# A change to a kernel

A Trainium2 kernel in Tile for eight cores. Each change is traced through the code before it is run; then its result is given, and at the end why.

## The inputs

From the reference program:

~~~python
D_MODEL = 1024
BATCH = 1
SEQ = 512
DEPTH = 2
CTX_LEN = 256
GRID_W = 64
HEAD_DIM = 64
N_HEADS_A = (D_MODEL // 2) // HEAD_DIM
N_KV_A = N_HEADS_A // 4
GQA_GROUP = N_HEADS_A // N_KV_A
WINDOW = 128
BLOCK = 128
BAND = BLOCK + 2 * WINDOW
CONV_CH = D_MODEL // 4
CONV_W = 3
DIFF_DIM = 32
N_HEADS_C = (D_MODEL // 4) // (2 * DIFF_DIM)
N_EXPERTS = 16
EXPERT_FF = D_MODEL
CAPACITY_FACTOR = 2
ROPE_THETA = 10000.0
EPS = 1e-6
NEG_INF = -1e30
A_Q = N_HEADS_A * HEAD_DIM
A_KV = N_KV_A * HEAD_DIM
C_QK = N_HEADS_C * 2 * DIFF_DIM
C_V = N_HEADS_C * 2 * DIFF_DIM
PROJ_SPLITS = (A_Q, A_KV, A_KV, CONV_CH, CONV_CH, CONV_CH, C_QK, C_QK, C_V)
PROJ_DIM = A_Q + 2 * A_KV + 3 * CONV_CH + 2 * C_QK + C_V
MIX_DIM = A_Q + CONV_CH + C_V
kernel_name = 'hybrid_parallel_heads_ec_moe_dit'
_drawn_inputs = setup_float32
def setup_float32(seed: int = 0) -> dict:
    key = jax.random.key(0)
    ks = jax.random.split(key, 20)
    D = D_MODEL
    f32 = jnp.float32
    def nrm(k, shape, s):
        return jax.random.normal(k, shape, f32) * s
    return {
        'x': nrm(ks[0], (BATCH, SEQ, D), 1.0),
        'c': nrm(ks[1], (BATCH, D), 1.0),
        'ctx': nrm(ks[2], (BATCH, CTX_LEN, D), 1.0),
        'c_ctx': nrm(ks[3], (D,), 1.0),
        'w_ada': nrm(ks[4], (DEPTH, D, 6 * D), 0.5 * D ** -0.5),
        'b_ada': nrm(ks[5], (DEPTH, 6 * D), 0.02),
        'norm1': 1.0 + nrm(ks[6], (DEPTH, D), 0.02),
        'norm2': 1.0 + nrm(ks[7], (DEPTH, D), 0.02),
        'w_in': nrm(ks[8], (DEPTH, D, PROJ_DIM), D ** -0.5),
        'w_out': nrm(ks[9], (DEPTH, MIX_DIM, D), MIX_DIM ** -0.5),
        'attn_sink': nrm(ks[10], (DEPTH, N_HEADS_A), 0.5),
        'conv_w': nrm(ks[11], (DEPTH, CONV_W, CONV_CH), CONV_W ** -0.5),
        'diff_lambda': nrm(ks[12], (DEPTH, 4, DIFF_DIM), 0.1),
        'diff_subln': 1.0 + nrm(ks[13], (DEPTH, 2 * DIFF_DIM), 0.02),
        'router': nrm(ks[14], (DEPTH, D, N_EXPERTS), D ** -0.5),
        'w_gate': nrm(ks[15], (DEPTH, N_EXPERTS, D, EXPERT_FF), D ** -0.5),
        'w_up': nrm(ks[16], (DEPTH, N_EXPERTS, D, EXPERT_FF), D ** -0.5),
        'w_down': nrm(ks[17], (DEPTH, N_EXPERTS, EXPERT_FF, D), EXPERT_FF ** -0.5),
        'norm_final': 1.0 + nrm(ks[18], (D,), 0.02),
    }
def setup_float32(seed=0):
    import zlib
    import numpy as np
    out = dict(_drawn_inputs(seed))
    spreads = {}
    factors = {'norm1': 5.367,
     'norm2': 6.235,
     'attn_sink': 8.0,
     'diff_subln': 190.915,
     'norm_final': 23.819,
     'diff_lambda': 2.739}
    for name, (base, spread) in spreads.items():
        noise = np.random.default_rng([zlib.crc32(name.encode()), seed]).standard_normal(out[name].shape)
        drawn = base * np.exp(spread * noise) if base else spread * noise
        out[name] = __import__('jax').numpy.asarray(drawn.astype(out[name].dtype))
    for name, factor in factors.items():
        out[name] = (out[name] * factor).astype(out[name].dtype)
    return out
def setup_inputs():
    return {k: jnp.asarray(v).astype(jnp.bfloat16) for k, v in setup_float32(0).items()}
~~~

## The kernel

This version passes the check below. Parts that the changes do not touch are left out, as marked.

~~~python
import math
from contextlib import ExitStack
import ml_dtypes
import numpy as np
import concourse.bass as bass
import concourse.tile as tile
from concourse import mybir
F32 = mybir.dt.float32
BF = mybir.dt.bfloat16
I32 = mybir.dt.int32
ALU = mybir.AluOpType
ACT = mybir.ActivationFunctionType
# ... lines 13 to 17 left out
NPBF = ml_dtypes.bfloat16
# ... lines 19 to 52 left out
def _constants():
# ... lines 54 to 81 left out
    selc = np.zeros((128, 14, 128), np.float32)
# ... lines 83 to 96 left out
    return dict(
# ... lines 98 to 102 left out
        selc=selc.reshape(128, 14 * 128).astype(NPBF),
        sel36=sel36.astype(NPBF),
    )
def kernel(tc, ins, outs):
# ... lines 107 to 111 left out
    V, A, PE, mm = nc.vector, nc.scalar, nc.tensor, nc.tensor.matmul
    def bc(ap, shape):
        return ap.to_broadcast(shape)
    with ExitStack() as es:
        es.enter_context(tc.manual_schedule(engines={mybir.EngineType.SP}))
        wp = es.enter_context(tc.sbuf_pool(name="wp", bufs=1))
        sp = es.enter_context(tc.sbuf_pool(name="sp", bufs=1))
        st = es.enter_context(tc.sbuf_pool(name="st", bufs=1))
        pp = es.enter_context(tc.psum_pool(name="pp", bufs=1))
        def ps(name, dt=F32):
            return pp.tile([128, 1024 if dt == F32 else 2048], dt, name=name, tag="ps", bufs=2)
        def pb(name, dt=F32):
            return pp.tile([128, 512 if dt == F32 else 1024], dt, name=name, tag="pb", bufs=4)
        def allgather(name, dst, src, pattern, kind="repeat", sizes=None):
            sizes = sizes or ({"a": 16} if "(b a)" in pattern else None)
            with tc.collective(replica_groups=G8, shared_outs=[dst], sems=1, stream=name) as cc:
                (s,) = cc.sems
                inc = cc.remote_dma_broadcast_einops(dst, src, remote_sem=s, **{kind: pattern}, sizes=sizes)
                return cc.wait_inc(s, inc, acquire=[dst])
        def pe_order():
            return tc.manual_schedule(engines={mybir.EngineType.PE})
        def warm(cnt, src=None):
# ... lines 134 to 139 stand in the diff
                mybir.DependencyInfo(mybir.DependencyClass.Sync, mybir.DependencyReason.DATA),
                reason=why,
            )
        chain, gates = [], {}
        def wload(o, i):
            d = nc.sync.dma_start(out=o, in_=i)
            if len(chain) >= DEPTH:
                after(d, chain[-DEPTH], "bounded weight stream")
            chain.append(d)
# ... lines 149 to 151 left out
        def load_ada(l):
            ts = []
            for h in range(2):
                t = wt(f"ada{l}{h}")[:, 0:3072].rearrange("p (k n) -> p k n", k=4)
# ... lines 156 to 164 left out
        def load_win(l, between=None):
# ... lines 166 to 207 left out
        def load_moe(l, ts, part):
            every = [
                (e, nm, h) for e in range(2)
                for nm, h in (("w_gate", 0), ("w_up", 0), ("w_gate", 1), ("w_up", 1), ("w_down", 0), ("w_down", 1))
            ]
            for e, nm, h in every[part]:
                t = wt(f"{nm}{l}{e}{h}")[:].rearrange("p (k n) -> p k n", k=4)
                for q in range(2):
                    wload(
                        t[:, 2 * q:2 * q + 2],
                        ins[nm][l, e, h * 512 + q * 256:h * 512 + q * 256 + 256, :].rearrange(
                            "(k p) n -> p k n", p=128
                        ),
                    )
                ts[nm, e, h] = t
        bfc = sp.tile([128, 396], BF, name="bfc")
# ... lines 224 to 234 stand in the diff
            (0, ins["b_ada"].rearrange("l (k p) -> (l k) p", p=128)),
            (12, ins["norm1"].rearrange("l (k p) -> (l k) p", p=128)),
            (28, ins["norm2"].rearrange("l (k p) -> (l k) p", p=128)),
            (44, ins["norm_final"].rearrange("(k p) -> k p", p=128)),
            (52, ins["conv_w"].rearrange("l j (k p) -> (l j k) p", p=128)),
        ):
            nc.gpsimd.dma_start(out=vrow[r0:r0 + src.shape[0], :], in_=src)
        nc.gpsimd.dma_start(out=vrow[64:66, 0:64], in_=ins["diff_subln"][:, :])
        nc.gpsimd.dma_start(out=vrow[64:66, 64:128], in_=ins["diff_subln"][:, :])
        sinkb = sp.tile([128, 16], BF, name="sinkb")
        lamb = sp.tile([128, 256], BF, name="lamb")
        nc.gpsimd.dma_start(out=sinkb[:], in_=ins["attn_sink"].rearrange("l h -> (l h)").partition_broadcast(128))
        nc.gpsimd.dma_start(out=lamb[:], in_=ins["diff_lambda"].rearrange("l a d -> (l a d)").partition_broadcast(128))
        epsb = sp.tile([128, 1], F32, name="epsb")
        V.memset(epsb[:], EPS)
        f32c = sp.tile([128, 384 + 64 + 96], F32, name="f32c")
        swA, swC, bd = (f32c[:, i * 128:(i + 1) * 128] for i in range(3))
        iota, ind = f32c[:, 384:448], f32c[0:2, 448:544]
        selc = sp.tile([128, 14, 128], BF, name="selc")
# ... lines 254 to 264 left out
        def load_selc():
            wload(selc[:].rearrange("p a b -> p (a b)"), cst["selc"][:, :])
        win = load_win(0, (load_consts, load_selc))
        wload(maskt[:], cst["mask"][bass.ds(pid, 1), :, :].rearrange("o p f -> (o p) f"))
        k0 = len(chain)
        for l in range(2):
            wload(rout[:, l], ins["router"][l].rearrange("(k p) e -> p k e", p=128))
        gates["wout0"] = chain[k0]
        wout = load_wout(0)
        wload(trib[:], cst["tri"][:, :])
# ... lines 275 to 288 stand in the diff
            return st.tile([128, 8, 96], BF, name="sq", tag="sq")
        def stat(sq, n):
            pss = pb("pss")
            for k in range(8):
                mm(pss[:, 0:n], ones, sq[:, k, 0:n], start=(k == 0), stop=(k == 7))
            return rsqrt(pss[:, 0:n], n, 1.0 / 1024)
        def stat_rows(sq, n):
            pss = pb("psr")
# ... lines 297 to 301 left out
        def scale_feat(dst, src, a_, n, k0, k1, op=ALU.mult):
# ... lines 303 to 311 left out
        def by_r(dst, src, r, a, b):
            V.tensor_tensor(dst[:, a:b], src[:, a:b], bc(r.unsqueeze(1), [128, b - a, 96]), ALU.mult)
        def norm_mod(md, first, sq):
# ... lines 315 to 317 left out
            else:
# ... lines 319 to 322 left out
                warm(10)
            for a, b in HALVES:
                if first:
                    scale_feat(h, h[:, a:b], md["A1"], 96, a, b)
                else:
                    by_r(h, h, r, a, b)
                scale_feat(h, h[:, a:b], md["B1"], 96, a, b, ALU.add)
                split(hh, hl, h, 96, a, b)
            return hh, hl
        def modulation_mm(l, ada):
            pm = pb(f"pm{l}")
            for k in range(8):
                for t in range(6):
                    mm(
                        pm[:, t * 4:t * 4 + 4], ada[k // 4][:, k % 4, t * 128:(t + 1) * 128],
# ... lines 338 to 344 stand in the diff
            V.tensor_tensor(mo[:], mo[:], pmv[:, :, 1], ALU.add)
            md = sp.tile([128, 8, 12], F32, name=f"md{l}")
# ... lines 347 to 354 stand in the diff
                a = sp.tile([128, 8, 2], F32, name=f"modA{l}{i}")
                V.tensor_scalar(a[:], mv[:, i * 8:i * 8 + 8, :], 1.0, None, ALU.add)
                V.tensor_tensor(a[:], a[:], bc(nt[:, l].unsqueeze(2), [128, 8, 2]), ALU.mult)
                Aa.append(a)
            return dict(
                A1=Aa[0], A2=Aa[1],
                B1=mv[:, 0:8, :], g1=mv[:, 16:24, :], B2=mv[:, 24:32, :], g2=mv[:, 40:48, :],
            )
        def router_bias(l, md):
            bh = sp.tile([128, 2, 8, 2], BF, name=f"bh{l}")
            V.tensor_copy(bh[:, 0], md["B2"])
            V.tensor_tensor(bh[:, 1], md["B2"], bh[:, 0], ALU.subtract)
            p1 = pb("pb1")
# ... lines 368 to 370 left out
            bw = sp.tile([2, 16], F32, name=f"bw{l}")
            V.tensor_copy(bw[:], p1[0:2, 0:16])
            p2 = pb("pb2")
            mm(p2[0:96, 0:16], ind, bw[:], start=True, stop=True)
            lb = sp.tile([96, 16], F32, name=f"lb{l}")
            V.tensor_copy(lb[:], p2[0:96, 0:16])
            md["lb"] = lb
# ... lines 378 to 383 stand in the diff
            V.tensor_copy(cT[:], pc0[:, 0:16])
            sg = sp.tile([128, 16], F32, name="sg")
            A.activation(sg[:], cT[:], ACT.Exp, scale=-1.0)
            V.tensor_scalar(sg[:], sg[:], 1.0, None, ALU.add)
            V.reciprocal(sg[:], sg[:])
            V.tensor_tensor(sg[:], sg[:], cT[:], ALU.mult)
            sT = sp.tile([128, 8, 2, 2], BF, name="sT")
# ... lines 391 to 401 stand in the diff
            V.tensor_copy(vT[:], pv_[:, 0:66])
            bT = vT[:, 0:12].rearrange("p (l t) -> p l t", l=2)
            n1T = vT[:, 12:28].rearrange("p (l k) -> p l k", l=2)
            n2T = vT[:, 28:44].rearrange("p (l k) -> p l k", l=2)
# ... lines 406 to 421 stand in the diff
        rowfc = sp.tile([128, 1], F32, name="rowfc")
        def small_rows():
            skv = sinkb[:].rearrange("p (l i h) -> p l i h", l=2, h=2)
            V.tensor_copy(sinkx[0:64], skv[0:64, :, :, 0])
            V.tensor_copy(sinkx[64:128], skv[64:128, :, :, 1])
            skc = sinkb[:, 0:8].rearrange("p (g h) -> p g h", g=2)
            for i in range(4):
                V.tensor_copy(sinkc[32 * i:32 * i + 32], skc[32 * i:32 * i + 32, :, i])
            lm = sp.tile([128, 2, 2, 32], F32, name="lm")
            lbv = lamb[:].rearrange("p (l a b d) -> p l a b d", l=2, a=2, b=2)
            lams = sp.tile([128, 2, 2], F32, name="lams")
            for l in range(2):
                V.tensor_tensor(lm[:, l], lbv[:, l, :, 0, :], lbv[:, l, :, 1, :], ALU.mult)
            V.tensor_reduce(lams[:], lm[:], AX.X, ALU.add)
            A.activation(lams[:], lams[:], ACT.Exp)
            for l in range(2):
                li = 0.8 - 0.6 * math.exp(-0.3 * l)
                V.memset(rowf[0:64, l:l + 1], 1.0)
                V.tensor_tensor(rowf[64:128, l:l + 1], lams[64:128, l, 1:2], lams[64:128, l, 0:1], ALU.subtract)
                V.tensor_scalar(rowf[64:128, l:l + 1], rowf[64:128, l:l + 1], -li, None, ALU.add)
                if l == 0:
                    for i in range(4):
                        s = slice(32 * i, 32 * i + 32)
                        if i % 2 == 0:
                            V.memset(rowfc[s], 1.0)
                        else:
                            V.tensor_tensor(rowfc[s], lams[s, 0, 1:2], lams[s, 0, 0:1], ALU.subtract)
                            V.tensor_scalar(rowfc[s], rowfc[s], -li, None, ALU.add)
        hal = sp.tile([128, 10, 8], F32, name="hal")
        V.memset(hal[:], 0.0)
        SA, SC = 64 ** -0.5, 32 ** -0.5
        def layer(l, md, win, wout, moe, gate_on_v, gate_on_h, mid, sq1):
            last = l == 1
# ... lines 455 to 460 left out
            def proj(o, w, nt=96):
                for k in range(8):
                    mm(o[:, 0:nt], w[:, k], hh[:, k, 0:nt], start=(k == 0), stop=False)
                    mm(o[:, 0:nt], w[:, k], hl[:, k, 0:nt], start=False, stop=(k == 7))
# ... lines 465 to 484 left out
            qf = st.tile([128, 6, 96], F32, name="qf", tag="ht")
            for i in range(2):
                proj(pq[:, 512 + i * 96:608 + i * 96], win[f"qC{i}"], n)
            A.activation(
                qf[:, 4:6, 0:n], pq[:, 512:704].rearrange("p (a b) -> p a b", a=2)[:, :, 0:n], ACT.Copy, scale=SC
            )
            kg = ((0, 1, 0), (1, 3, 2))
            prk = pb("prk")
            swap(prk, kf, kg)
            pvv = pb("pvv")
            for o, m, w in ((0, 128, win["vA"]), (128, 256, win["vC"])):
                for k in range(8):
                    mm(pvv[0:96, o:o + m], hh[:, k, :], w[:, k], start=(k == 0), stop=False)
                    mm(pvv[0:96, o:o + m], hl[:, k, :], w[:, k], start=False, stop=(k == 7))
            rotate(kf, prk, kg)
# ... lines 500 to 509 stand in the diff
                for z in range(2):
                    if i < 2:
                        mm(o, selc[:, 10 + i * 2 + z], k2[:, z, 0], start=(z == 0), stop=(z == 1))
                    else:
                        hd = i - 2
                        mm(o, selc[:, 4 + (hd % 2) * 2 + z], k2[:, z, 1 + hd // 2], start=(z == 0), stop=(z == 1))
            ks = st.tile([128, 6, 96], BF, name="ks", tag="ks")
            A.activation(ks[:, 0:3].rearrange("p a b -> p (a b)"), pks[0][:, 0:288], ACT.Copy)
            ks_done = V.tensor_copy(ks[:, 3:6].rearrange("p a b -> p (a b)"), pks[1][:, 0:288])
            kall = sp.tile([128, 8, 6, 96], BF, name=f"kall{l}", tag="big1")
            allgather(
                "k", kall[:].rearrange("p r t q -> p r (t q)"), ks[:].rearrange("p t q -> p (t q)"),
                "R p f -> S p R f",
            )
            vs = st.tile([96, 2, 384], BF, name="vs", tag="vs")
            after(A.activation(vs[:, 0], pvv[0:96, 0:384], ACT.Copy), ks_done, "keys first")
            V.tensor_tensor(vs[:, 1], pvv[0:96, 0:384], vs[:, 0], ALU.subtract)
            vall = sp.tile([128, 6, 2, 384], BF, name=f"vall{l}", tag="big2")
            vwait = allgather(
                "v", vall[:].rearrange("p b z f -> p b (z f)"), vs[:].rearrange("p z f -> p (z f)"),
                "R (b a) f -> S (R a) b f",
            )
            after(gate_on_v, vwait, "exchange first")
            qx = st.tile([128, 2, 6, 64], BF, name="qx", tag="qx")
            qc = st.tile([128, 2, 6, 32], BF, name="qc", tag="qc")
            def split_q(a, b):
                A.activation(qx[:, 0, a:b], qf[:, a:b, 0:64], ACT.Copy)
                V.tensor_tensor(qx[:, 1, a:b], qf[:, a:b, 0:64], qx[:, 0, a:b], ALU.subtract)
# ... lines 538 to 543 stand in the diff
                qf[:, 0:4, 0:n], pq[:, 0:384].rearrange("p (a b) -> p a b", a=4)[:, :, 0:n], ACT.Copy, scale=SA
            )
            prq = pb("prqC")
# ... lines 547 to 558 stand in the diff
                    for j in range(2):
                        o = (hd % 2) * 256 + z * 128 + j * 64
                        mm(psq[hd // 2][:, o:o + 64], selc[:, (hd % 2) * 2 + j], qx[:, z, 4 + hd // 2, :], start=True, stop=True)
# ... lines 562 to 567 stand in the diff
                    for hl_ in range(2):
                        o = (i % 2) * 256 + z * 128 + hl_ * 64
                        mm(psq[i // 2][:, o:o + 64], selc[:, 8 + hl_], qx[:, z, i, :], start=True, stop=True)
# ... lines 571 to 614 stand in the diff
                nm = st.tile([128, 1], F32, name="nm", tag="nm", bufs=4)
                V.tensor_reduce(nm[:], S[:, 0:ww], AX.X, ALU.max, negate=True)
                P = st.tile([128, 776], BF, name="P", tag="P", bufs=3)
                sm = st.tile([128, 1], F32, name="sm", tag="sm", bufs=4)
                A.activation(P[:, 0:ww], S[:, 0:ww], ACT.Exp, bias=nm[:], accum_out=sm[:])
                V.reciprocal(sm[:], sm[:])
                if rf is None:
                    V.tensor_scalar(P[:, 0:w], P[:, 0:w], sm[:], None, ALU.mult)
                else:
                    V.tensor_scalar(P[:, 0:w], P[:, 0:w], sm[:], rf, ALU.mult, ALU.mult)
                return P
            def flip(P, w):
                pt = pb("pt", BF)
                for b in range(w // 128):
                    PE.transpose(pt[:, b * 128:(b + 1) * 128], P[:, b * 128:(b + 1) * 128], ident)
# ... lines 630 to 632 left out
            def flip_sum(P, w, i2_):
                pt = pb("pt")
# ... lines 635 to 637 left out
                A.activation(PT[:, 0:w // 2], pt[:, 0:w // 2], ACT.Copy)
# ... lines 639 to 645 left out
                            dst, lhs(b0 + i, z), PT[:, i * pitch + c0:i * pitch + c1],
                            start=(i == 0 and z == 0), stop=(i == nbk - 1 and z == 1),
                        )
# ... lines 649 to 654 stand in the diff
                def score():
                    S = ps("S")
                    for z in range(2):
                        mm(S[:, 0:512], qsC[:, h, z, :], kv_[:, 2 + h, 0:4], start=(z == 0), stop=(z == 1))
                    for z in range(2):
                        mm(S[:, 512:768], qsC[:, h, z, :], kv_[:, 2 + h, 4:6], start=(z == 0), stop=(z == 1))
                    return S
                def values(PT):
                    if hp == 0:
                        poC[u] = pb("poC")
# ... lines 665 to 667 left out
                return (
                    score, lambda S: softmax_rows(S, 768, False, rowf[:, l:l + 1]),
                    lambda P: flip_sum(P, 768, i2), values,
                )
            def tile_Cc(u):
                def score():
                    S = pb("Sc")
# ... lines 675 to 693 left out
            def tile_A(i):
                g = i // 2
                def score():
                    S = ps("S")
# ... lines 698 to 714 left out
            def tile_Ac(g):
                def score():
                    S = pb("Sc")
# ... lines 718 to 732 left out
            def diff_norm():
# ... lines 734 to 745 left out
            def conv_out():
                hv = hal[:].rearrange("p r (c j) -> p r c j", c=2)
                for d0, j, off in ((0, 1, 0), (65, 0, 2), (66, 3, 0), (99, 2, 2)):
                    V.tensor_copy(
                        up[:, :, d0:d0 + 1],
# ... lines 751 to 754 left out
                for c in range(2):
                    nc.gpsimd.tensor_scalar(yc[:, c], up[:, c, 0:98], cvT[:, l, 0, c:c + 1], None, ALU.mult)
                    for j in (1, 2):
                        nc.gpsimd.tensor_scalar(yt[:, c], up[:, c, j:j + 98], cvT[:, l, j, c:c + 1], None, ALU.mult)
                        nc.gpsimd.tensor_tensor(yc[:, c], yc[:, c], yt[:, c], ALU.add)
                nc.gpsimd.tensor_tensor(gb[:, :, 0:64], yc[:, :, 0:64], gb[:, :, 0:64], ALU.mult)
                if not last:
                    nc.gpsimd.tensor_tensor(gb[:, :, 64:96], yc[:, :, 66:98], gb[:, :, 64:96], ALU.mult)
# ... lines 763 to 797 stand in the diff
                        out_mm(d, k, False, k == 3 and d == b - 1)
            gt = st.tile([128, 8, 96], F32, name="gt", tag="h")
            xa = st.tile([128, 8, 96], F32, name="xa", tag="xa")
            sq = new_sq()
            hh, hl = new_split()
            plg, pss = pb("plg"), pb("psr")
            for a, b in HALVES:
                pv = pox[:, a * 128:b * 128].rearrange("p (k t) -> p k t", k=4)
                scale_feat(gt, pv, md["g1"], n, a, b)
                V.tensor_tensor(xT[:, a:b, 0:n], xT[:, a:b, 0:n], gt[:, a:b, 0:n], ALU.add)
                square(sq, n, a, b)
                scale_feat(xa, xT[:, a:b], md["A2"], n, a, b)
# ... lines 810 to 816 left out
            r2 = rms_rows(pss, n)
            aff = st.tile([96, 16], F32, name="aff", tag="aff")
            V.scalar_tensor_tensor(aff[0:n], plg[0:n, 0:16], r2, md["lb"][0:n], ALU.mult, ALU.add)
# ... lines 820 to 822 left out
            A.activation(aff[0:n], aff[0:n], ACT.Exp, bias=lgm[0:n], accum_out=lgs[0:n])
            V.reciprocal(lgs[0:n], lgs[0:n])
            aff_done = V.tensor_scalar(aff[0:n], aff[0:n], lgs[0:n], None, ALU.mult)
            affc = sp.tile([128, nb, 2], F32, name=f"affc{l}")
            allgather("affc", affc[:], aff[0:n], "R (b a) (S e) -> S (R a) b e", "rearrange", {"a": 16, "e": 2})
            pht = pb("pht", BF)
# ... lines 829 to 835 stand in the diff
            if gate_on_h is not None:
                after(gate_on_h, hwait, "exchange first")
            apc = st.tile([128, 6, 2, 3], BF, name="apc", tag="apc")
            are = st.tile([128, 6, 2], F32, name="are", tag="are")
# ... lines 840 to 844 left out
            warm(6)
            pat = pb("pat", BF)
            PE.transpose(pat[0:6 * nb, 0:128], apc[:, 0:nb].rearrange("p b e k -> p (b e k)"), ident)
# ... lines 848 to 850 left out
            for e in range(2):
                ar = ps("ar")
                ars.append(ar)
                for b in range(nb):
                    mm(
                        ar[:, b * 128:(b + 1) * 128], bc(sel36[0:6 * nb, b * 2 + e:b * 2 + e + 1], [6 * nb, 128]),
# ... lines 857 to 863 stand in the diff
            def rank_of(e):
                rk = st.tile([128, 6], F32, name="rk", tag="rk", bufs=2)
                pcs = pb("pcs")
                mm(pcs[:, 0:nb], ident, nkb[:, 0:nb], start=True, stop=False)
# ... lines 868 to 895 left out
            ns = 64 if last else 96
            def gather(e):
# ... lines 898 to 917 left out
                if not last:
# ... lines 919 to 921 left out
                    V.tensor_tensor(
                        xs[:, 4:8, 64:96], pcx[:, 4:8], bc(md["B2"][:, 4:8, 1:2], [128, 4, 32]), ALU.add
                    )
                return xs
            acts = [st.tile([128, 8, 96], BF, name="act", tag="P", bufs=3) for _ in range(2)]
            def gate_up(e, xs, fh):
                pg, pu = pb("pg"), pb("pu")
                for f in range(4):
                    fc = (fh * 4 + f) * 128
                    for nm, pt_ in (("w_gate", pg), ("w_up", pu)):
                        for k in range(8):
                            mm(
                                pt_[:, f * 128:f * 128 + ns], moe[nm, e, k // 4][:, k % 4, fc:fc + 128],
                                xs[:, k, 0:ns], start=(k == 0), stop=(k == 7),
                            )
# ... lines 937 to 949 stand in the diff
                    for f in range(8):
                        mm(
                            py[0:ns, 0:512], acts[e][:, f, 0:ns],
                            moe["w_down", e, f // 4][:, f % 4, dh * 512:(dh + 1) * 512],
                            start=(f == 0), stop=(f == 7),
                        )
                    o = slice(dh * 512, dh * 512 + 512)
                    A.activation(YX[64 * e:64 * e + 64, o], py[0:64, 0:512], ACT.Copy)
                    if not last:
# ... lines 959 to 965 stand in the diff
            gate_up(0, xs0, 1)
            gate_up(1, xs1, 0)
            gate_up(1, xs1, 1)
            ox2 = ohx[:].rearrange("p b e s -> p b (e s)")
            oc2 = ohc[:].rearrange("p b e s -> p b (e s)")
            pgt = pb("pgt")
            for b in range(4):
                mm(pgt[:, 0:6], ox2[:, b, :], apv[:, b, :], start=(b == 0), stop=(b == 3))
            if not last:
# ... lines 975 to 977 left out
            for e in range(2):
                V.tensor_reduce(
                    gx[64 * e:64 * e + 64, 0:1], pgt[64 * e:64 * e + 64, 3 * e:3 * e + 3], AX.X, ALU.add
                )
                if not last:
                    V.tensor_reduce(
                        gx[32 * e:32 * e + 32, 1:2], pgt[32 * e:32 * e + 32, 8 + 3 * e:11 + 3 * e], AX.X, ALU.add
                    )
            pw = pb("pw", BF)
            for b in range(4):
                PE.transpose(pw[:, b * 128:(b + 1) * 128], ox2[:, b, :], ident)
            WX = st.tile([128, 512], BF, name="WX", tag="WX")
            V.tensor_scalar(WX[:], pw[:, 0:512], gx[:, 0:1], None, ALU.mult)
            if not last:
                pwc = pb("pwc", BF)
                for b in range(2):
# ... lines 994 to 1004 stand in the diff
                    mm(pc_[:, 0:512], YX[:, k * 128:(k + 1) * 128], WX[:], start=True, stop=True)
                    src = pc_[:, 0:512].rearrange("p (b r a) -> p b r a", b=4, r=8)
                    if k % 2 == 0:
                        A.activation(pdv[:, k - a, 0:4], src, ACT.Identity, scale=md["g2"][:, k, 0:1])
                    else:
                        V.tensor_scalar(pdv[:, k - a, 0:4], src, md["g2"][:, k, 0:1], None, ALU.mult)
                    if not last:
                        pd_ = pb("pd")
                        mm(pd_[:, 0:256], YC[:, k * 128:(k + 1) * 128], WC[:], start=True, stop=True)
                        src = pd_[:, 0:256].rearrange("p (b r a) -> p b r a", b=2, r=8)
                        if k % 2 == 1:
# ... lines 1016 to 1022 stand in the diff
                prcs.append(prc)
# ... lines 1024 to 1035 stand in the diff
            return sqn
        ada1 = load_ada(1)
        k0 = len(chain)
        load_moe(0, moe, slice(11, 12))
# ... lines 1040 to 1047 left out
        def prefetch():
            nxt["md"] = modulation(1, modulation_mm(1, ada1))
        sq1 = layer(0, md0, win, wout, moe, gates["wout0"], gates["late0"], prefetch, None)
        sqf = layer(1, nxt["md"], win1, wout1, moe1, moe1_first, None, lambda: None, sq1)
        t = st.tile([128, 8, 96], F32, name="ft", tag="h")
        fh, fl = new_split()
# ... lines 1054 to 1069 left out
~~~

## The check

Each version is built for the chip and then run in the instruction-level simulator with its race detector on. The run must end, and the outputs must be finite and agree with the reference within bounds. A version can fail by a data race, a semaphore race, a deadlock, NaN or inf, wrong values, a read of memory that it has not written, or a refusal by the build. The simulator fills memory that was never written with NaN and refuses most reads of bytes that still belong to an earlier tile. Tile gives a tile its slot at its first write; tiles of one tag take their slots in the order in which the code first writes them, while other ready work may be reordered; a deadlock over slots is found when the kernel is built.

## Change 1, to the kernel above

~~~diff
--- before.py
+++ after.py
@@ -134,6 +134,12 @@
             w = pb("warm")
             for _ in range(cnt):
                 mm(w[:, 0:512], ident, trib[:] if src is None else src, start=True, stop=True)
+        def nosync(later, earlier, why):
+            tc.add_manual_dep(
+                later.ins, earlier.ins.name,
+                mybir.DependencyInfo(mybir.DependencyClass.NoSync, mybir.DependencyReason.DATA),
+                reason=why,
+            )
         def after(later, earlier, why):
             tc.add_manual_dep(
                 later.ins, earlier.ins.name,
@@ -224,11 +230,13 @@
         nc.sync.dma_start(out=bfc[:], in_=cst["bfc"][:, :])
         ident, ones, i2, i2c, nkb = bfc[:, 0:128], bfc[:, 128:256], bfc[:, 256:320], bfc[:, 320:384], bfc[:, 384:396]
         crow = sp.tile([16, 128], BF, name="crow")
-        nc.scalar.dma_start(out=crow[0:8, :], in_=ins["c"][0].rearrange("(k p) -> k p", p=128))
-        nc.scalar.dma_start(out=crow[8:16, :], in_=ins["c_ctx"].rearrange("(k p) -> k p", p=128))
+        nc.gpsimd.dma_start(out=crow[0:8, :], in_=ins["c"][0].rearrange("(k p) -> k p", p=128))
+        nc.gpsimd.dma_start(out=crow[8:16, :], in_=ins["c_ctx"].rearrange("(k p) -> k p", p=128))
         xin = st.tile([96, 1024], BF, name="xin", tag="ht")
         nc.scalar.dma_start(out=xin[0:64, :], in_=ins["x"][0, :, :])
         nc.scalar.dma_start(out=xin[64:96, :], in_=ins["ctx"][0, :, :])
+        LN, EXP = "natural_log_exp_and_others", "exp_and_others"
+        A.preload_act_table_set(LN)
         ada = load_ada(0)
         vrow = sp.tile([66, 128], BF, name="vrow")
         for r0, src in (
@@ -275,14 +283,17 @@
         wload(sel36[:], cst["sel36"][:, :])
         moe = {}
         load_moe(0, moe, slice(0, 11))
+        table = []
         segs_all = ((0, 64, 0), (64, 96, 1))
         def rsqrt(v, n, scale, np_=128):
             y = st.tile([128, n], F32, name="rsy", tag="rsy", bufs=2)
             t = st.tile([128, n], F32, name="rst", tag="rst", bufs=2)
-            A.activation(t[0:np_], v, ACT.Ln, bias=epsb[0:np_], scale=scale)
+            ln = A.activation(t[0:np_], v, ACT.Ln, bias=epsb[0:np_], scale=scale)
+            if table:
+                nosync(ln, table[-1], "table")
             A.activation(y[0:np_], t[0:np_], ACT.Exp, scale=-0.5)
             return y[0:np_]
-        HALVES = ((0, 4), (4, 8))
+        HALVES, PARTS = ((0, 4), (4, 8)), ((0, 5), (5, 8))
         def square(sq, n, a, b):
             A.activation(sq[:, a:b, 0:n], xT[:, a:b, 0:n], ACT.Square)
         def new_sq():
@@ -338,7 +349,7 @@
                         sT[:, k].rearrange("p z s -> p (z s)"), start=(k == 0 and t == 0), stop=(k == 7 and t == 5),
                     )
             return pm
-        def modulation(l, pm, between=None):
+        def modulation(l, pm):
             pmv = pm[:, 0:24].rearrange("p (t z s) -> p t z s", z=2, s=2)
             mo = sp.tile([128, 6, 2], F32, name=f"mo{l}")
             V.tensor_tensor(mo[:], pmv[:, :, 0], bc(bT[:, l].unsqueeze(2), [128, 6, 2]), ALU.add)
@@ -347,8 +358,6 @@
             w = allgather("mod", md[:], mo[:].rearrange("p t s -> p (t s)"), "R p f -> S p R f")
             if l == 0:
                 after(gates["kk0"], w, "exchange first")
-            if between is not None:
-                between()
             mv = md[:].rearrange("p r (t s) -> p (r t) s", s=2)
             Aa = []
             for i, nt in ((1, n1T), (4, n2T)):
@@ -378,6 +387,14 @@
         with tc.manual_schedule(
             engines={mybir.EngineType.PE, mybir.EngineType.DVE, mybir.EngineType.Activation}
         ):
+            xT = sp.tile([128, 8, 96], F32, name="xT")
+            pxt = pb("pxt", BF)
+            for k in range(8):
+                PE.transpose(pxt[:, k * 96:(k + 1) * 96], xin[:, k * 128:(k + 1) * 128], ident[0:96, 0:96])
+            V.tensor_copy(xT[:].rearrange("p k t -> p (k t)"), pxt[:, 0:768])
+            sq0 = new_sq()
+            for a, b in HALVES:
+                square(sq0, 96, a, b)
             pc0 = pb("pc0", BF)
             PE.transpose(pc0[:, 0:16], crow[:, :], ident[0:16, 0:16])
             cT = sp.tile([128, 16], F32, name="cT")
@@ -391,11 +408,9 @@
             sgv = sg[:].rearrange("p (s k) -> p k s", s=2)
             V.tensor_copy(sT[:, :, 0], sgv)
             V.tensor_tensor(sT[:, :, 1], sgv, sT[:, :, 0], ALU.subtract)
-            xT = sp.tile([128, 8, 96], F32, name="xT")
-            pxt = pb("pxt", BF)
-            for k in range(8):
-                PE.transpose(pxt[:, k * 96:(k + 1) * 96], xin[:, k * 128:(k + 1) * 128], ident[0:96, 0:96])
-            V.tensor_copy(xT[:].rearrange("p k t -> p (k t)"), pxt[:, 0:768])
+            h0 = st.tile([128, 8, 96], F32, name="h", tag="h")
+            r0 = stat(sq0, 96)
+            by_r(h0, xT, r0, 0, 8)
             pv_ = pb("pvec", BF)
             PE.transpose(pv_[:, 0:66], vrow[:, :], ident[0:66, 0:66])
             vT = sp.tile([128, 66], F32, name="vT")
@@ -406,16 +421,9 @@
             nfT = vT[:, 44:52]
             cvT = vT[:, 52:64].rearrange("p (l j k) -> p l j k", l=2, j=3)
             slT = vT[:, 64:66]
-            sq0 = new_sq()
-            for a, b in HALVES:
-                square(sq0, 96, a, b)
-            h0 = st.tile([128, 8, 96], F32, name="h", tag="h")
             pm0 = modulation_mm(0, ada)
-            def first_scale():
-                r0 = stat(sq0, 96)
-                warm(14, ada[0][:, 0, 0:512])
-                by_r(h0, xT, r0, 0, 8)
-            md0 = modulation(0, pm0, first_scale)
+            warm(10, ada[0][:, 0, 0:512])
+            md0 = modulation(0, pm0)
         sinkx = sp.tile([128, 2, 4], BF, name="sinkx")
         sinkc = sp.tile([128, 2], BF, name="sinkc")
         rowf = sp.tile([128, 2], F32, name="rowf")
@@ -500,10 +508,7 @@
             k2 = st.tile([128, 2, 3, 96], BF, name="k2", tag="k2")
             A.activation(k2[:, 0], kf[:], ACT.Copy)
             V.tensor_tensor(k2[:, 1], kf[:], k2[:, 0], ALU.subtract)
-            pcv = ps("pcv")
-            def slot(p, i):
-                o = (i // 5) * 512 + (i % 5) * 96
-                return p[:, o:o + 96]
+            pcv = pb("pcv0"), pb("pcv1")
             pks = pb("pks0"), pb("pks1")
             for i in range(6):
                 o = pks[i // 3][:, (i % 3) * 96:(i % 3) * 96 + 96]
@@ -538,6 +543,9 @@
                 if not last:
                     A.activation(qc[:, 0, a:b], qf[:, a:b, 64:96], ACT.Copy)
                     V.tensor_tensor(qc[:, 1, a:b], qf[:, a:b, 64:96], qc[:, 0, a:b], ALU.subtract)
+            def cproj(i):
+                o = i * 96 if i < 5 else 0
+                proj(pcv[i // 5][:, o:o + 96], win[f"c{i}"], n)
             for h in range(4):
                 proj(pq[:, h * 96:h * 96 + 96], win[f"qA{h}"], n)
             A.activation(
@@ -547,12 +555,12 @@
             swap(prq, qf, ((4, 6, 2),))
             rotate(qf, prq, ((4, 6, 2),))
             split_q(4, 6)
+            cproj(0)
             prq = pb("prqA")
             swap(prq, qf, ((0, 4, 0),))
             rotate(qf, prq, ((0, 4, 0),))
             split_q(0, 4)
-            for i in range(2):
-                proj(slot(pcv, i), win[f"c{i}"], n)
+            cproj(1)
             psq = pb("psqC0"), pb("psqC1")
             for hd in range(4):
                 for z in range(2):
@@ -562,6 +570,7 @@
             qsC = st.tile([128, 4, 2, 128], BF, name="qsC", tag="scr0")
             A.activation(qsC[:, 0:2].rearrange("p a b c -> p (a b c)"), psq[0][:, 0:512], ACT.Copy)
             V.tensor_copy(qsC[:, 2:4].rearrange("p a b c -> p (a b c)"), psq[1][:, 0:512])
+            cproj(2)
             psq = pb("psqA0"), pb("psqA1")
             for i in range(4):
                 for z in range(2):
@@ -571,44 +580,6 @@
             qsA = st.tile([128, 4, 2, 128], BF, name="qsA", tag="scr1")
             A.activation(qsA[:, 0:2].rearrange("p a b c -> p (a b c)"), psq[0][:, 0:512], ACT.Copy)
             V.tensor_copy(qsA[:, 2:4].rearrange("p a b c -> p (a b c)"), psq[1][:, 0:512])
-            for i in range(2, 6):
-                proj(slot(pcv, i), win[f"c{i}"], n)
-            if not last:
-                psq = pb("psqx0"), pb("psqx1")
-                for hd in range(4):
-                    for z in range(2):
-                        for j in range(2):
-                            o = hd * 128 + z * 64 + j * 32
-                            mm(psq[0][:, o:o + 32], selc[:, (hd % 2) * 2 + j], qc[:, z, 4 + hd // 2, :], start=True, stop=True)
-                for g in range(2):
-                    for z in range(2):
-                        for q in range(4):
-                            o = g * 256 + z * 128 + q * 32
-                            mm(psq[1][:, o:o + 32], selc[:, 8 + q % 2], qc[:, z, 2 * g + q // 2, :], start=True, stop=True)
-                qsx = st.tile([128, 1024], BF, name="qsx", tag="vs")
-                A.activation(qsx[:, 0:512], psq[0][:, 0:512], ACT.Copy)
-                V.tensor_copy(qsx[:, 512:1024], psq[1][:, 0:512])
-                qsCc = qsx[:, 0:512].rearrange("p (h z m) -> p h z m", h=4, z=2)
-                qsAc = qsx[:, 512:1024].rearrange("p (g z m) -> p g z m", g=2, z=2)
-            cin = st.tile([128, 2, 96], F32, name="cin", tag="cin")
-            gb = st.tile([128, 2, 96], F32, name="gb", tag="gb")
-            up = st.tile([128, 2, 100], F32, name="up", tag="up")
-            hs = st.tile([128, 2, 4], F32, name="hs", tag="hs")
-            if last:
-                V.memset(up[:], 0.0)
-                V.memset(hs[:], 0.0)
-            A.activation(cin[:, :, 0:n], pcv[:, 0:192].rearrange("p (a b) -> p a b", a=2)[:, :, 0:n], ACT.Copy)
-            A.activation(gb[:, :, 0:n], pcv[:, 192:384].rearrange("p (a b) -> p a b", a=2)[:, :, 0:n], ACT.Copy)
-            for c, o in ((0, 384), (1, 512)):
-                for a, b, d in ((0, 64, 1), (64, 96, 67)):
-                    if a < n:
-                        V.tensor_tensor(up[:, c, d:d + b - a], pcv[:, o + a:o + b], cin[:, c, a:b], ALU.mult)
-            for i, j in ((0, 1), (1, 64), (2, 67), (3, 98)):
-                if not last or i < 2:
-                    V.tensor_copy(hs[:, :, i:i + 1], up[:, :, j:j + 1])
-            allgather("hal", hal[:, 1:9, :], hs[:].rearrange("p c j -> p (c j)"), "R p f -> S p R f")
-            if l == 0:
-                small_rows()
             kv_ = kall[:].rearrange("p r t (b a) -> p t b r a", a=16)
             def softmax_rows(S, w, sink, rf):
                 ww = w + 1 if sink else w
@@ -649,6 +620,47 @@
             yh = st.tile([128, 8, 96], BF, name="yh", tag="yh")
             yl = st.tile([128, 8, 96], BF, name="yl", tag="yl")
             yT = st.tile([128, 2, 96], F32, name="yT", tag="yT")
+            gb = st.tile([128, 2, 96], F32, name="gb", tag="gb")
+            up = st.tile([128, 2, 100], F32, name="up", tag="up")
+            if not last:
+                qsx = st.tile([128, 1024], BF, name="qsx", tag="vs")
+                qsCc = qsx[:, 0:512].rearrange("p (h z m) -> p h z m", h=4, z=2)
+                qsAc = qsx[:, 512:1024].rearrange("p (g z m) -> p g z m", g=2, z=2)
+            def conv_in():
+                for i in range(3, 6):
+                    cproj(i)
+                if not last:
+                    psq = pb("psqx0"), pb("psqx1")
+                    for hd in range(4):
+                        for z in range(2):
+                            for j in range(2):
+                                o = hd * 128 + z * 64 + j * 32
+                                mm(psq[0][:, o:o + 32], selc[:, (hd % 2) * 2 + j], qc[:, z, 4 + hd // 2, :], start=True, stop=True)
+                    for g in range(2):
+                        for z in range(2):
+                            for q in range(4):
+                                o = g * 256 + z * 128 + q * 32
+                                mm(psq[1][:, o:o + 32], selc[:, 8 + q % 2], qc[:, z, 2 * g + q // 2, :], start=True, stop=True)
+                    A.activation(qsx[:, 0:512], psq[0][:, 0:512], ACT.Copy)
+                    V.tensor_copy(qsx[:, 512:1024], psq[1][:, 0:512])
+                cin = st.tile([128, 2, 96], F32, name="cin", tag="cin")
+                hs = st.tile([128, 2, 4], F32, name="hs", tag="hs")
+                if last:
+                    V.memset(up[:], 0.0)
+                    V.memset(hs[:], 0.0)
+                A.activation(cin[:, :, 0:n], pcv[0][:, 0:192].rearrange("p (a b) -> p a b", a=2)[:, :, 0:n], ACT.Copy)
+                A.activation(gb[:, :, 0:n], pcv[0][:, 192:384].rearrange("p (a b) -> p a b", a=2)[:, :, 0:n], ACT.Copy)
+                for c, o in ((0, 384), (1, 0)):
+                    for a, b, d in ((0, 64, 1), (64, 96, 67)):
+                        if a < n:
+                            V.tensor_tensor(up[:, c, d:d + b - a], pcv[c][:, o + a:o + b], cin[:, c, a:b], ALU.mult)
+                for i, j in ((0, 1), (1, 64), (2, 67), (3, 98)):
+                    if not last or i < 2:
+                        V.tensor_copy(hs[:, :, i:i + 1], up[:, :, j:j + 1])
+                allgather("hal", hal[:, 1:9, :], hs[:].rearrange("p c j -> p (c j)"), "R p f -> S p R f")
+                if l == 0:
+                    with tc.issue_after(ks_done.ins):
+                        small_rows()
             poC = {}
             def tile_C(h):
                 u, hp = h // 2, (h % 2) * 64
@@ -763,35 +775,46 @@
                 A.activation(yh[:, 4:6, 0:n], gb[:, :, 0:n], ACT.Copy)
                 V.tensor_tensor(yl[:, 4:6, 0:n], gb[:, :, 0:n], yh[:, 4:6, 0:n], ALU.subtract)
             C, CC, AA, AC = tile_C, tile_Cc, tile_A, tile_Ac
+            pox_ = []
+            def out_mm(d, k, start, stop):
+                if not pox_:
+                    pox_.append(ps("pox"))
+                w = wout[k][:, d * 128:(d + 1) * 128]
+                o = pox_[0][:, d * 128:d * 128 + n]
+                mm(o, w, yh[:, k, 0:n], start=start, stop=False)
+                mm(o, w, yl[:, k, 0:n], start=False, stop=stop)
+            def out_part(ks):
+                for k in ks:
+                    for d in range(8):
+                        out_mm(d, k, k == 4 and d % 4 == 0, False)
             if last:
                 order = [C(0), AA(0), C(1), AA(1), C(2), C(3), AA(2), AA(3)]
-                hooks = {2: conv_out, 7: diff_norm}
+                hooks = {3: conv_out, 6: diff_norm}
             else:
-                order = [C(0), AA(0), C(1), AA(1), C(2), CC(0), C(3), CC(1), AA(2), AC(0), AA(3), AC(1)]
-                hooks = {3: conv_out, 9: diff_norm}
+                order = [C(0), AA(0), C(1), AC(0), C(2), AA(1), CC(0), C(3), CC(1), AC(1), AA(2), AA(3)]
+                hooks = {5: conv_out, 10: diff_norm}
             T = len(order)
             Ss = {t: order[t][0]() for t in range(2)}
             PTs = {}
             for t in range(T):
                 P = order[t][1](Ss.pop(t))
+                if t == 0:
+                    conv_in()
                 if t + 2 < T:
                     Ss[t + 2] = order[t + 2][0]()
+                if t == T - 2:
+                    out_part((4, 5))
+                if t == T - 1:
+                    out_part((0, 1))
                 PTs[t] = order[t][2](P)
                 if t:
                     order[t - 1][3](PTs.pop(t - 1))
                 if t in hooks:
                     hooks[t]()
+            out_part((6, 7))
             order[T - 1][3](PTs.pop(T - 1))
             router_bias(l, md)
-            pox = ps("pox")
-            def out_mm(d, k, start, stop):
-                w = wout[k][:, d * 128:(d + 1) * 128]
-                o = pox[:, d * 128:d * 128 + n]
-                mm(o, w, yh[:, k, 0:n], start=start, stop=False)
-                mm(o, w, yl[:, k, 0:n], start=False, stop=stop)
-            for ki, k in enumerate((4, 5, 6, 7, 0, 1)):
-                for d in range(8):
-                    out_mm(d, k, ki == 0 and d % 4 == 0, False)
+            pox = pox_[0]
             for a, b in HALVES:
                 for k in (2, 3):
                     for d in range(a, b):
@@ -829,7 +852,11 @@
             for k in range(8):
                 PE.transpose(pht[0:n, k * 128:(k + 1) * 128], hh[:, k, 0:n], ident)
             ht = st.tile([96, 1024], BF, name="ht", tag="ht")
-            after(A.activation(ht[0:n, 0:512], pht[0:n, 0:512], ACT.Identity, scale=r2), aff_done, "router first")
+            hta = A.activation(ht[0:n, 0:512], pht[0:n, 0:512], ACT.Identity, scale=r2)
+            after(hta, aff_done, "router first")
+            to_tanh = A.preload_act_table_set(EXP)
+            nosync(to_tanh, hta, "table")
+            tanhs = []
             V.tensor_scalar(ht[0:n, 512:1024], pht[0:n, 512:1024], r2, None, ALU.mult)
             h2 = sp.tile([128, nb, 1024], BF, name=f"h2{l}", tag="big1")
             hwait = allgather("h2", h2[:], ht[0:n, :], "R (b a) c -> S (R a) b c")
@@ -857,7 +884,7 @@
                         apT[0:6 * nb], start=True, stop=True,
                     )
             mid()
-            warm(8)
+            warm(3)
             ohx = st.tile([128, 4, 2, 64], BF, name="ohx", tag="ohx")
             ohc = st.tile([128, 2, 2, 32], BF, name="ohc", tag="ohc")
             blocks = ((0, 4),) if last else ((0, 4), (4, 2))
@@ -937,13 +964,27 @@
                 av = pg[:, 0:512].rearrange("p (f t) -> p f t", f=4)[:, :, 0:ns]
                 uv = pu[:, 0:512].rearrange("p (f t) -> p f t", f=4)[:, :, 0:ns]
                 th = st.tile([128, 4, 96], F32, name="th", tag="PT", bufs=3)
-                A.activation(th[:, :, 0:ns], av, ACT.Exp, scale=-1.0)
-                V.tensor_scalar(th[:, :, 0:ns], th[:, :, 0:ns], 1.0, 3e38, ALU.add, ALU.min)
-                V.reciprocal(th[:, :, 0:ns], th[:, :, 0:ns])
-                V.tensor_tensor(th[:, :, 0:ns], th[:, :, 0:ns], av, ALU.mult)
-                V.tensor_tensor(acts[e][:, fh * 4:fh * 4 + 4, 0:ns], th[:, :, 0:ns], uv, ALU.mult)
+                t_ = A.activation(th[:, :, 0:ns], av, ACT.Tanh, scale=0.5)
+                tanhs.append(t_)
+                nosync(t_, to_tanh, "table")
+                V.scalar_tensor_tensor(th[:, :, 0:ns], th[:, :, 0:ns], 1.0, av, ALU.add, ALU.mult)
+                V.scalar_tensor_tensor(
+                    acts[e][:, fh * 4:fh * 4 + 4, 0:ns], th[:, :, 0:ns], 0.5, uv, ALU.mult, ALU.mult
+                )
             YX = st.tile([128, 1024], BF, name="YX", tag="ht")
             YC = st.tile([64, 1024], BF, name="YC", tag="vs")
+            def down_both():
+                for dh in range(2):
+                    py = ps("py")
+                    for f in range(8):
+                        for e in range(2):
+                            mm(
+                                py[64 * e:64 * e + 64, 0:512], acts[e][:, f, 0:64],
+                                moe["w_down", e, f // 4][:, f % 4, dh * 512:(dh + 1) * 512],
+                                start=(f == 0), stop=(f == 7),
+                            )
+                    A.activation(YX[:, dh * 512:dh * 512 + 256], py[:, 0:256], ACT.Copy)
+                    V.tensor_copy(YX[:, dh * 512 + 256:dh * 512 + 512], py[:, 256:512])
             def down(e):
                 for dh in range(2):
                     py = ps("py")
@@ -959,7 +1000,6 @@
                         V.tensor_copy(YC[32 * e:32 * e + 32, o], py[64:96, 0:512])
             rank_of(0)
             xs0 = gather(0)
-            warm(5)
             rank_of(1)
             gate_up(0, xs0, 0)
             xs1 = gather(1)
@@ -994,11 +1034,18 @@
                     PE.transpose(pwc[0:64, b * 128:(b + 1) * 128], oc2[:, b, :], ident)
                 WC = st.tile([64, 256], BF, name="WC", tag="WC")
                 V.tensor_scalar(WC[:], pwc[0:64, 0:256], gx[0:64, 1:2], None, ALU.mult)
-            down(0)
-            down(1)
+            to_ln = A.preload_act_table_set(LN)
+            for t_ in tanhs:
+                nosync(to_ln, t_, "table")
+            table.append(to_ln)
+            if last:
+                down_both()
+            else:
+                down(0)
+                down(1)
             prcs = []
-            for hf, (a, b) in enumerate(HALVES):
-                psd = sp.tile([128, 8, 4, n], BF, name=f"psd{l}{hf}", tag=("big2", "psd1")[hf])
+            for hf, (a, b) in enumerate(PARTS):
+                psd = sp.tile([128, 8, b - a, n], BF, name=f"psd{l}{hf}", tag=("big2", "psd1")[hf])
                 pdv = psd[:].rearrange("p r k (b a) -> p k b r a", a=16)
                 for k in range(a, b):
                     pc_ = pb("pc")
@@ -1016,7 +1063,7 @@
                             A.activation(pdv[:, k - a, 4:6], src, ACT.Identity, scale=md["g2"][:, k, 1:2])
                         else:
                             V.tensor_scalar(pdv[:, k - a, 4:6], src, md["g2"][:, k, 1:2], None, ALU.mult)
-                prc = sp.tile([128, 8, 4 * n], BF, name=f"prc{l}{hf}", tag=("big1", "prc1")[hf])
+                prc = sp.tile([128, 8, (b - a) * n], BF, name=f"prc{l}{hf}", tag=("big1", "prc1")[hf])
                 allgather(
                     f"comb{hf}", prc[:], psd[:].rearrange("p r k t -> p r (k t)"), "R p S f -> S p R f", "rearrange"
                 )
@@ -1024,12 +1071,12 @@
             warm(8)
             pac = ps("pac")
             sqn = new_sq()
-            for hf, (a, b) in enumerate(HALVES):
-                o = pac[:, hf * 512:hf * 512 + 4 * n]
+            for hf, (a, b) in enumerate(PARTS):
+                o = pac[:, hf * 512:hf * 512 + (b - a) * n]
                 for rr in range(8):
                     mm(o, ident, prcs[hf][:, rr, :], start=(rr == 0), stop=(rr == 7))
                 V.tensor_tensor(
-                    xT[:, a:b, 0:n], xT[:, a:b, 0:n], o.rearrange("p (k t) -> p k t", k=4), ALU.add
+                    xT[:, a:b, 0:n], xT[:, a:b, 0:n], o.rearrange("p (k t) -> p k t", k=b - a), ALU.add
                 )
                 square(sqn, n, a, b)
             region.close()
~~~

### Trace

1. The diff, in order.
 - `nosync` helper: adds edges only.
 - `crow` loads move from the scalar queue to gpsimd. `A.preload_act_table_set(LN)` is added.
 - `table` list; `rsqrt` gains a nosync edge; `PARTS` is ((0,5),(5,8)).
 - `modulation` loses `between`; `xT`, `sq0`, `h0` and `r0` move earlier; `warm(10)` follows `modulation_mm`.
 - `pcv` changes from one `ps` tile to two `pb` tiles; `cproj(i)` replaces `slot`.
 - The conv input, the `psqx` work, `hal` gather and `small_rows()` move into `conv_in()`, called at t == 0 of the tile loop.
 - `out_mm`/`out_part` move into the loop; tile order and hooks change.
 - `to_tanh`, `to_ln`, and the Tanh form of the gate; `down_both` for the last layer.
 - `psd`/`prc`/`pac` use 5 and 3 feature blocks.

2. Prologue. Who writes what `stat(sq0, 96)` reads? `xin` is loaded on the scalar queue, transposed into `pxt`, copied to `xT`, and squared by `square(sq0, 96, a, b)`, all above `r0 = stat(sq0, 96)`. `ones` and `ident` come from `bfc`, `epsb` from `V.memset(epsb[:], EPS)`. `table` is an empty list there, so `if table:` is false. `by_r(h0, xT, r0, 0, 8)` writes all of `h0`. `crow` still has both of its eight-row halves loaded. `warm(10, ada[0][:, 0, 0:512])` reads loaded weights, into a tile that nothing reads. This part closes.

3. `pcv`. Slots i = 0..4 lie at 0, 96, 192, 288, 384 in `pcv[0]`, ending at 480 of 512 fp32. Slot 5 lies at 0 of `pcv[1]`. The readers use 0:192, 192:384, then `((0, 384), (1, 0))` with `pcv[c]`, so c = 0 reads slot 4 and c = 1 reads slot 5. The indices agree. Do the groups in one bank clobber each other? Each `proj` starts with `start=(k == 0)` and runs to its stop before the next one, so a later clear of the bits costs an earlier finished group nothing; the PSUM page of the Trainium skill says that only bits are cleared and not data.

4. `pb` slots in `conv_in`, layer 0. Live: `pcv0`, then `pcv1` at `cproj(5)`, then `psqx0` and `psqx1`: four, and `bufs=4`. The query tiles before them are evacuated by `qsC` and `qsA` copies. No flip and no `poC` has been written before `conv_in`. At t = 0 the two `S` tiles sit in `ps`. The count fits.

5. `conv_in` moves reads and writes in program order. What did the moved block write that something above the call now reads? Its products are `qsx`, `gb`, `up`, `hal`, and, through `small_rows()`, `sinkx`, `sinkc`, `rowf`, `rowfc`. The loop is:
 `P = order[t][1](Ss.pop(t))`
 `if t == 0: conv_in()`.
 Trip t = 0 in layer 0: `order[0]` is `C(0)`, i.e. `tile_C(0)`. Its second element is `lambda S: softmax_rows(S, 768, False, rowf[:, l:l + 1])`, so `rf` is `rowf[:, 0:1]`, not None. `softmax_rows` then takes its else branch and issues `V.tensor_scalar(P[:, 0:w], P[:, 0:w], sm[:], rf, ALU.mult, ALU.mult)`, which reads `rowf[:, 0:1]` on all 128 partitions.

6. Who writes `rowf` before that read? The tile comes from `rowf = sp.tile([128, 2], F32, name="rowf")`, which writes nothing. The printed writers are `V.memset(rowf[0:64, l:l + 1], 1.0)` and the two vector instructions on `rowf[64:128, l:l + 1]`, all inside `small_rows`. The printed call is `if l == 0: with tc.issue_after(ks_done.ins): small_rows()` at the end of `conv_in`. Before the change the call stood above the definition of `softmax_rows`, so it was traced first. Now it is traced after the t = 0 softmax.

7. Could Tile or the edge repair that order? Dependencies are tracked from the order in which instructions are traced: the read of `rowf` comes first, so the later memset is ordered as a write after that read. `tc.issue_after(ks_done.ins)` only puts the small-row instructions behind the `ks_done` copy on its engine; it orders none of them before the softmax multiply. Also, a tile gets its slot at its first write, and at the multiply `rowf` has had none. So the read meets a tile with no written bytes on every schedule. Left-out lines 455 to 460 and 465 to 484 stand in `layer` before the loop, but a further writer of `rowf` there is not shown.

8. Does the same hold for the other products? `sinkx` and `sinkc` belong to the A-side softmaxes, which run from t = 1 on, after `conv_in`; their scores are partly left out. AA(0)'s score is built before the loop, `Ss = {t: order[t][0]() for t in range(2)}`, and whether it reads `sinkx` lies in lines 698 to 714, left out. `qsx` serves `CC` and `AC`; AC(0) is order 3, scored at t = 1, after `conv_in`. `conv_out` is at hook 5 (hook 3 in the last layer). Those close.

9. Output projection. `out_part((4, 5))` at t = T-2 is 10 in layer 0 (conv hook at 5) and 6 in layer 1 (hook 3). `out_part((6, 7))` follows the `diff_norm` hook (10, and 6). `pox` takes the `ps` slot left by `S` number T-2, with `S` number T-1 in the other. The start flags fall at k = 4, d = 0 and d = 4, the first matmul of each bank, an idiom that the Trainium skill's PSUM page gives for groups open at once in one bank.

10. Gate and tables. Tanh(x/2): (th + 1)·av·0.5·uv equals silu(av)·uv. Each `scalar_tensor_tensor` has one PSUM tensor. The ScalarE page lists tanh in `exp_and_others`, and exp and ln in the other set. `to_tanh` follows `hta`, `to_ln` follows the tanhs, and later `Ln` follows `to_ln`: no cycle.

11. `down_both` writes `py` partitions 0:64 and 64:128, different quadrants of one bank, so the interleaved groups keep separate bits. `PARTS`: 5·96 = 480 fits one bank, `k=b - a` agrees with `psd` and `prc`, and `psd00` has 8·5·96·2 = 7680 bytes against 9216 for `vall` in `big2`. These close.

12. Weighing. One certain fault stands: in layer 0's first softmax, `rowf` is read before `small_rows` has been traced, so its bytes were never written. It is met at the first attention tile, before anything built on it. It could surface as NaN downstream, but the unwritten read itself comes first. The forecast is a read of unwritten memory.

Verdict before the run: it reads memory that it has not written, or goes out of bounds (chance of passing: 3 in 100).

### Result

The version read memory that it had not written, or went out of bounds.

~~~text
concourse.bass_interp.WorkerFailure: Worker process crashed during simulation: 1 (exit code 1), 5 (exit code 1), 6 (exit code 1), 8 (exit code 1)
Worker 1 raised RuntimeError: Attempt to read data for sbuf tensor sinkx_332 (id: 53) accessed memory that's uninitialized
(The other workers' errors are in this exception's `raised`, and on stderr.)
~~~

## Trying a fix

Worker 1's message names `sinkx_332`, read while uninitialized; workers 1, 5, 6 and 8 crashed, and only worker 1's error is printed. The writers of `sinkx` are the two copies in `small_rows()`, which the change moved to the end of `conv_in()`. That call follows both `Ss = {t: order[t][0]() for t in range(2)}` and the softmax of t = 0. `AA(0)` is order 1, so its score is traced first; it likely reads the sink column in left-out lines. Step 8 left this reader open. The `rowf` read of steps 5 to 7 is the same slip. A repair must trace `small_rows()` before both. Its old place above `kv_` does so and also covers `sinkc` and `rowfc`; calling it just before the t = 0 softmax would miss the score.

~~~diff
--- before.py
+++ after.py
@@ -581,4 +581,7 @@
             A.activation(qsA[:, 0:2].rearrange("p a b c -> p (a b c)"), psq[0][:, 0:512], ACT.Copy)
             V.tensor_copy(qsA[:, 2:4].rearrange("p a b c -> p (a b c)"), psq[1][:, 0:512])
+            if l == 0:
+                with tc.issue_after(ks_done.ins):
+                    small_rows()
             kv_ = kall[:].rearrange("p r t (b a) -> p t b r a", a=16)
             def softmax_rows(S, w, sink, rf):
@@ -659,7 +662,4 @@
                         V.tensor_copy(hs[:, :, i:i + 1], up[:, :, j:j + 1])
                 allgather("hal", hal[:, 1:9, :], hs[:].rearrange("p c j -> p (c j)"), "R p f -> S p R f")
-                if l == 0:
-                    with tc.issue_after(ks_done.ins):
-                        small_rows()
             poC = {}
             def tile_C(h):
~~~

All four row tiles are now written before the first score and softmax are traced, so each read depends on its writer. The edge to `ks_done` points to an earlier copy, so it closes no cycle, and no tile or byte is added. `conv_in` keeps its new place. The remaining risk is a fault hidden behind the early crash: the split output projection, the interleaved `down_both` groups or the regrouped combine. Their counts and start flags agree, so a pass is likely. Chance of passing: 84 in 100.

The patched version passed the check.

The pass confirms that tracing `small_rows()` before the scores and the t = 0 softmax is enough; the patched version was not run on a chip. It does not show which left-out line read `sinkx`: that `AA(0)`'s score did is likely only, and so is the claim that a call just before the softmax "would miss the score". The patch cures the fault. It gives up only the place of `small_rows()` inside `conv_in()`; the rest of the change stays.

## Why change 1 failed

The deciding rule is that Tile's dependencies follow the accesses in the order in which they are traced, so a write traced after a read is ordered behind it and cannot feed it. Before the change, the call of `small_rows()` stood above the definition of `softmax_rows` and ahead of every score.

A chip would be harmed too (not run): layer 0's first tiles would use leftover SBUF bytes as row factors and, likely, sinks, because the code orders the writes after the reads.

The trace in hindsight. Steps 5 to 7 decided it, through `rowf`, a sibling of the tensor that the message names.

Step 8 is false for `sinkx` where it places its reads in "the A-side softmaxes, which run from t = 1 on, after `conv_in`": those softmaxes do run there, but `sinkx` was read unwritten, likely by `AA(0)`'s score, traced before the loop. The step itself raised that possibility and left it to left-out lines 698 to 714. The result makes its "Those close" false for `sinkx`; it does not name the reading line, and nothing shown contradicts the step for `sinkc`.

Step 12's "it is met at the first attention tile" is not borne out: the quoted worker stopped at `sinkx`. The `rowf` read follows from the printed code but is shown by no quoted run; the patched version is free of it. The sums 480, 7680 and 9216 recount correctly.

To carry over. When a helper that fills several shared tiles is moved into a callback, list every tile it writes and find the first traced read of each, including scores built ahead of the loop. An edge to an earlier instruction does not put the writes before those reads.
